# Hybrid layer: window pooling, gated linear attention, cross-attention, gated convolutional feed-forward

A Trainium2 kernel in Tile, and a series of changes to it. Each change is traced through the code, then its result is given.

The kernel runs one layer over 1024 tokens in two blocks of 512: a pooling and gated-linear-attention mixer, cross-attention to 256 memory rows, and a gated feed-forward part computed with Strassen-like half products. Large products use fp32r pairs of a high and a low part, three matmuls each, accumulated in eight PSUM banks split into `psA` (5) and `psB` (3). Most weights pass through one `Stream`, which makes units in the order of `ws.make`; jobs in `plan` take them in that same order, and `fill` and `weave` interleave job steps with other code by a cost budget. Activations, loaded rows and raw early weights share 40 slots of the tag "big", each 4 KiB per partition. Data dependencies between tiles order the engines, and during the start `pin` also keeps loads and weight splits in program order.

## The inputs

The reference program's inputs, by name, type and shape:

~~~text
x: float32 [1, 1024, 1024]
mem: float32 [1, 256, 1024]
norm_mix_w: float32 [1, 1024]
w_in: float32 [1, 1024, 2064]
pool_w: float32 [1, 4, 128, 128]
pool_scale: float32 [1, 512]
gk_w2: float32 [1, 16, 256]
gk_b: float32 [1, 256]
gla_norm_w: float32 [1, 128]
w_out: float32 [1, 1024, 1024]
norm_xattn_w: float32 [1, 1024]
norm_mem_w: float32 [1, 1024]
xattn_wq: float32 [1, 1024, 1024]
xattn_wkv: float32 [1, 1024, 2048]
xattn_wo: float32 [1, 1024, 1024]
norm_ffn_w: float32 [1, 1024]
ffn_w_up: float32 [1, 1024, 5632]
ffn_conv_w: float32 [1, 3, 5632]
ffn_conv_b: float32 [1, 5632]
ffn_w_down: float32 [1, 2816, 1024]
norm_final_w: float32 [1024]
~~~

## The kernel

This version passes the check below.

~~~python
from contextlib import ExitStack
import concourse.bass as bass
import concourse.tile as tile
from concourse import mybir
from concourse.masks import make_identity
from concourse._compat import with_exitstack
F32 = mybir.dt.float32
F32R = mybir.dt.float32r
AF = mybir.ActivationFunctionType
ALU = mybir.AluOpType
AX = mybir.AxisListType
PSUM = bass.MemoryType.PSUM
P = 128
T = 1024
D = 1024
KT = D // P
TB = 512
NB = T // TB
M = 256
DFF = 2816
NF = DFF // P
EPS = 1e-6
WINDOWS = (2, 4, 8, 16)
HALO = 16
HK = KT // 2
OFF_Q, OFF_K, OFF_V, OFF_R = 512, 768, 1024, 1552
class Pair:
    def __init__(self, hi, lo):
        self.hi, self.lo = hi, lo
    def __getitem__(self, idx):
        return Pair(self.hi[idx], self.lo[idx])
@with_exitstack
def hybrid_layer(ctx: ExitStack, tc: tile.TileContext, x, mem, w_in, pool_w, gk_w2, gk_b, w_out, norm_xattn_w,
                 wq, wkv, wo, norm_ffn_w, w_up, w_down, norm_final_w, xT, memT, vecs, out):
    nc = tc.nc
    const = ctx.enter_context(tc.tile_pool(name="const", bufs=1))
    big = ctx.enter_context(tc.tile_pool(name="big", bufs=40))
    wts = ctx.enter_context(tc.tile_pool(name="wts", bufs=4))
    tmp = ctx.enter_context(tc.tile_pool(name="tmp", bufs=6))
    small = ctx.enter_context(tc.tile_pool(name="small", bufs=8))
    first = ExitStack()
    mixc = first.enter_context(tc.tile_pool(name="mixc", bufs=1))
    psA = ctx.enter_context(tc.tile_pool(name="psA", bufs=5, space=PSUM))
    psB = ctx.enter_context(tc.tile_pool(name="psB", bufs=3, space=PSUM))
    pin = tc.keep_in_program_order
    uid = [0]
    turn = [0]
    def nm(s):
        uid[0] += 1
        return f"{s}{uid[0]}"
    def f4(*shape):
        return big.tile([P, *shape], F32, tag="big", name=nm("f"))
    def r4(*shape):
        return big.tile([P, *shape], F32R, tag="big", name=nm("r"))
    def t2(n=528):
        return tmp.tile([P, n], F32, tag="tmp", name=nm("t"))
    def sc(n):
        return small.tile([P, n], F32, tag="small", name=nm("s"))
    def bankA():
        return psA.tile([P, 512], F32, tag="psA", name=nm("pa"))
    def bankB():
        return psB.tile([P, 512], F32, tag="psB", name=nm("pb"))
    def bankU():
        turn[0] += 1
        return (bankA if turn[0] % 8 in (0, 1, 5, 6, 7) else bankB)()
    def mm3(ps, l, r, start, stop):
        nc.tensor.matmul(ps, l.hi, r.hi, start=start, stop=False)
        nc.tensor.matmul(ps, l.hi, r.lo, start=False, stop=False)
        nc.tensor.matmul(ps, l.lo, r.hi, start=False, stop=stop)
    def split(dst, src, scale=None):
        if scale is None:
            nc.scalar.activation(dst.hi, src, AF.Copy)
            nc.vector.tensor_tensor(dst.lo, src, dst.hi.bitcast(F32), ALU.subtract)
        else:
            nc.scalar.activation(dst.hi, src, AF.Copy, scale=scale)
            nc.vector.scalar_tensor_tensor(dst.lo, src, scale, dst.hi.bitcast(F32), ALU.mult, ALU.subtract)
    def cols(src, c0):
        return chunk((src[:, c0:c0 + P].rearrange("(k p) c -> p k c", p=P), KT, P))
    def rows(src, k0, nk, c0, n, roomy=False):
        return chunk((src[k0 * P:(k0 + nk) * P, c0:c0 + n].rearrange("(k p) c -> p k c", p=P), nk, n), roomy)
    def wunit(src, a, b, roomy=False):
        if roomy:
            t = r4(2, a, b)
            w = Pair(t[:, 0], t[:, 1])
        else:
            w = Pair(wts.tile([P, a, b], F32R, tag="whi", name=nm("wh")),
                     wts.tile([P, a, b], F32R, tag="wlo", name=nm("wl")))
        ia = nc.scalar.activation(w.hi, src, AF.Copy)
        ib = nc.vector.tensor_tensor(w.lo, src, w.hi.bitcast(F32), ALU.subtract)
        if starting:
            pin(ia)
            pin(ib)
        return w
    def chunk(spec, lasting=False):
        src, a, b, roomy = *spec, early[0]
        raw = []
        def issue():
            if not raw:
                raw.append(f4(a, b) if roomy else wts.tile([P, a, b], F32, tag="wraw", bufs=2, name=nm("wr")))
                dma(raw[0], src)
        if roomy:
            issues.append(issue)
        def unit(half):
            issue()
            return wunit(raw[0][:, half * (a // 2):(half + 1) * (a // 2), :], a // 2, b, lasting)
        return [lambda: unit(0), lambda: unit(1)]
    early, issues = [False], []
    class Stream:
        AHEAD = 2
        def __init__(self):
            self.make, self.units, self.pos = [], [], 0
        def load(self, upto):
            while len(self.units) < min(upto, len(self.make)):
                self.units.append(self.make[len(self.units)]())
        def take(self, ahead=AHEAD):
            self.load(self.pos + 1 + ahead)
            w, self.units[self.pos] = self.units[self.pos], None
            self.pos += 1
            return w
    ws = Stream()
    starting, pinned = [True], [True]
    class Job:
        def __init__(self, specs, gen):
            self.specs, self.gen, self.done, self.open, self.limit = specs, gen, False, False, None
    plan = []
    def job(specs, gen):
        j = Job(specs, gen)
        for c in specs:
            ws.make.extend(c)
        plan.append(j)
        return j
    def step():
        if not plan or not plan[0].open:
            return None
        j = plan[0]
        if j.limit is not None:
            if j.limit == 0:
                return None
            j.limit -= 1
        if not hasattr(j.gen, "__next__"):
            j.gen = j.gen()
        for cost in j.gen:
            return cost
        j.done = True
        plan.pop(0)
        return 0.0
    def fill(us):
        while us > 0:
            c = step()
            if c is None:
                return
            us -= c
    def finish(j):
        while not j.done:
            plan[0].open, plan[0].limit = True, None
            step()
    def weave(chain):
        for us in chain:
            fill(us)
    def proj_feat(ps, h, n=TB):
        for k in range(KT):
            if k % 4 == 0:
                w = ws.take()
            mm3(ps, w[:, k % 4, :], h.k(k), k == 0, k == KT - 1)
            yield n * 3 / 2400
    def proj_tok(banks, feat, nk, step_k, n):
        for kc in range(0, nk, step_k // 2):
            w = ws.take()
            for i, ps in enumerate(banks):
                for kk in range(step_k // 2):
                    a = feat.k(kc + kk)
                    mm3(ps, a[:, i * P:(i + 1) * P], w[:, kk, :], kc + kk == 0, kc + kk == nk - 1)
                    yield n * 3 / 2400
    class Feat:
        def __init__(self, n, nk=KT):
            self.per = 1024 // n
            self.hi = [r4(self.per, n) for _ in range(nk // self.per)]
            self.lo = [r4(self.per, n) for _ in range(nk // self.per)]
        def k(self, k):
            return Pair(self.hi[k // self.per][:, k % self.per, :], self.lo[k // self.per][:, k % self.per, :])
        def slot(self, k):
            return Pair(self.hi[k // self.per], self.lo[k // self.per])
        def put(self, k0, nk, c0, n, src, scale=None):
            for j in range(0, nk, self.per):
                m = min(self.per, nk)
                t, o = (k0 + j) // self.per, (k0 + j) % self.per
                split(Pair(self.hi[t][:, o:o + m, c0:c0 + n], self.lo[t][:, o:o + m, c0:c0 + n]),
                      src[:, j:j + m, :], scale)
    class Parts:
        def __init__(self, n, *parts):
            self.n, self.parts = n, list(parts)
        def k(self, k):
            return self.parts[k // self.n].k(k % self.n)
        def slot(self, k):
            return self.parts[k // self.n].slot(k % self.n)
        def put(self, k0, nk, *a):
            self.parts[k0 // self.n].put(k0 % self.n, nk, *a)
    ident = const.tile([P, P], F32, name="ident")
    make_identity(nc, ident)
    halfneg = const.tile([P, 4], F32, name="halfneg")
    nc.gpsimd.memset(halfneg, -0.5)
    def dma(dst, src):
        ins = nc.sync.dma_start(out=dst, in_=src)
        if starting or pinned:
            pin(ins)
    def bcast_row(src, q=nc.gpsimd):
        w = f4(D)
        ins = q.dma_start(out=w, in_=src.partition_broadcast(P))
        if starting:
            pin(ins)
        return w
    def load_x(t):
        xt = f4(D)
        dma(xt, x[t * P:(t + 1) * P, :])
        return xt
    def inv_rms(xt, junk):
        ss, rs = sc(1), sc(1)
        nc.scalar.activation(junk, xt, AF.Square, scale=1.0 / 32, accum_out=ss)
        nc.gpsimd.tensor_scalar(ss, ss, EPS, None, ALU.add)
        nc.gpsimd.tensor_tensor(rs, ss, halfneg[:, 0:1], ALU.pow)
        return rs
    def normed(xt, wb, pool=None):
        y = pool.tile([P, D], F32, tag="y", name=nm("y")) if pool else f4(D)
        nc.vector.scalar_tensor_tensor(y, xt, inv_rms(xt, y), wb, ALU.mult, ALU.mult)
        return y
    def put_T(xn, feat, c0):
        pss = []
        for q in range(2):
            ps = bankB()
            for j in range(4):
                nc.tensor.transpose(ps[:, j * P:(j + 1) * P], xn[:, (4 * q + j) * P:(4 * q + j + 1) * P], ident)
            pss.append(ps.rearrange("p (k c) -> p k c", k=4))
            feat.put(4 * q, 4, c0, P, pss[q])
        return pss
    def norm_feat(tiles, wb, feat, lead=6.0):
        ahead = normed(tiles[0](), wb)
        yield lead
        for i in range(len(tiles)):
            xn = ahead
            if i + 1 < len(tiles):
                ahead = normed(tiles[i + 1](), wb)
            put_T(xn, feat, i * P)
            yield 5.0
    hmix = [None, None]
    vv, gl, kf, qf, rr, mixs = ([None, None] for _ in range(6))
    def vg_job(b):
        def gen():
            v = vv[b] = [f4(2, 512), f4(2, 512)]
            g = gl[b] = t2(64).rearrange("p (t c) -> p t c", t=4)
            for half in range(2):
                banks = [bankA() for _ in range(4)]
                yield from proj_tok([ps[:, 0:264] for ps in banks], hmix[b], KT, 4, 264)
                for i, ps in enumerate(banks):
                    vt = v[i // 2][:, i % 2, :]
                    if half == 0:
                        nc.scalar.activation(vt[:, 0:264], ps[:, 0:264], AF.Copy)
                    else:
                        nc.vector.tensor_copy(g[:, i, :], ps[:, 248:264])
                        nc.scalar.activation(vt[:, 264:512], ps[:, 0:248], AF.Copy)
        return job([rows(w_in, kc, 4, OFF_V + half * 264, 264) for half in range(2) for kc in (0, 4)], gen)
    def feat_job(src, c0, nf, h, evac, n=TB):
        def gen():
            for f in range(nf):
                ps = bankA()
                yield from proj_feat(ps[:, 0:n], h(), n)
                evac(f, ps[:, 0:n])
        return job([cols(src, c0 + f * P) for f in range(nf)], gen)
    def kq_job(b, off, dst):
        def evac(f, ps):
            if f == 0:
                dst[b] = f4(2, TB)
            nc.scalar.activation(dst[b][:, f, :], ps, AF.Copy)
        return feat_job(w_in, off, 2, lambda: hmix[b], evac)
    def r_job(b):
        def evac(f, ps):
            if f == 0:
                rr[b] = [f4(2, TB), f4(2, TB)]
            nc.scalar.activation(rr[b][f // 2][:, f % 2, :], ps, AF.Copy)
        return feat_job(w_in, OFF_R, 4, lambda: hmix[b], evac)
    def pool_mm(b, g, pooled):
        ps = bankB()
        nc.tensor.matmul(ps, poolw[:, g, :], pooled[:, 0:TB], start=True, stop=True)
        split(mixs[b].k(g), ps, pscale(g))
    def pool_job(b):
        def gen():
            pend = None
            for g, w in enumerate(WINDOWS):
                ps = bankA()
                yield from proj_feat(ps, hmix[b])
                pt = t2()
                nc.vector.tensor_copy(pt[:, 0:HALO], phalo[:, g, :])
                nc.scalar.activation(pt[:, HALO:], ps, AF.Copy)
                if b + 1 < NB:
                    nc.vector.tensor_copy(phalo[:, g, :], pt[:, TB:])
                s, o = pt, 0
                for j in range(g + 1):
                    d = 1 << j
                    o += d
                    s2 = t2()
                    nc.vector.tensor_tensor(s2[:, o:], s[:, o:], s[:, o - d:TB + HALO - d], ALU.add)
                    s = s2
                pooled = s2 = t2()
                nc.vector.scalar_tensor_tensor(pooled[:, 0:TB], s[:, HALO:], 1.0 / w, pt[:, HALO:], ALU.mult,
                                               ALU.subtract)
                if b == 0:
                    nc.vector.tensor_tensor(pooled[:, 0:w], s[:, HALO:HALO + w], invcnt[:, 0:w], ALU.mult)
                    nc.vector.tensor_tensor(pooled[:, 0:w], pooled[:, 0:w], pt[:, HALO:HALO + w], ALU.subtract)
                if pend:
                    pool_mm(*pend)
                    yield 0.9
                pend = (b, g, pooled)
            pool_mm(*pend)
        return job([cols(w_in, g * P) for g in range(4)], gen)
    xres = [None] * 8
    tiles = [0]
    def tile_job(src, feat, b, c0):
        def gen():
            us = [ws.take(0) for _ in range(8)]
            tiles[0] = 0
            for i in range(4):
                for h in range(2):
                    ps = bankA()
                    for k in range(KT):
                        mm3(ps[:, 0:256], feat().k(k)[:, i * P:(i + 1) * P], us[4 * h + k // 2][:, k % 2, :],
                            k == 0, k == KT - 1)
                        yield 0.32
                    xr = xres[4 * b + i][:, c0 + h * 256:c0 + (h + 1) * 256]
                    nc.vector.tensor_tensor(xr, ps[:, 0:256], xr, ALU.add)
                tiles[0] = i + 1
        return job([rows(src, kc, 4, c0 + h * 256, 256, h == 1) for h in range(2) for kc in (0, 4)], gen)
    def tok_job(src, feat, b, c0, n, reload=False):
        sk = 1024 // n
        def gen():
            banks = [bankA() for _ in range(4)]
            yield from proj_tok([ps[:, 0:n] for ps in banks], feat(), KT, sk, n)
            if reload:
                for i in range(4):
                    xres[4 * b + i] = load_x(4 * b + i)
            for i in range(4):
                xr = xres[4 * b + i][:, c0:c0 + n]
                nc.vector.tensor_tensor(xr, banks[i][:, 0:n], xr, ALU.add)
        return job([rows(src, kc, sk, c0, n) for kc in range(0, KT, sk)], gen)
    att = {}
    def kmem_evac(f, ps):
        if f == 0:
            att["K"] = Feat(M)
        def close():
            k = t2(M)
            nc.vector.tensor_tensor(k, ps, att["rs"], ALU.mult)
            att["K"].put(f, 1, 0, M, k.unsqueeze(1))
        if att["wait"] is None:
            close()
        else:
            att["wait"].append(close)
    def vmem_gen():
        V = att["V"] = [Pair(r4(D), r4(D)) for _ in range(2)]
        for half in range(2):
            banks = [bankA() for _ in range(2)]
            yield from proj_tok(banks, att["m"], KT, 2, 512)
            for i in range(2):
                split(V[i][:, half * 512:(half + 1) * 512], banks[i], att["rsm"][i])
    hx, oo = [None, None], [None, None]
    def q_job(b, hd):
        def evac(f, ps):
            if f == 0:
                att["q", b, hd] = Feat(TB, 2)
            att["q", b, hd].put(f, 1, 0, TB, ps.unsqueeze(1), 0.0625)
        return feat_job(wq, hd * 256, 2, lambda: hx[b], evac)
    J = {}
    early[0] = True
    J["km"] = feat_job(wkv, 0, 8, lambda: att["m"], kmem_evac, M)
    J["vm"] = job([rows(wkv, kc, 2, D + half * 512, 512) for half in range(2) for kc in range(0, KT, 2)], vmem_gen)
    early[0] = False
    for b in range(NB):
        J["vg", b] = vg_job(b)
        J["k", b] = kq_job(b, OFF_K, kf)
        J["q", b] = kq_job(b, OFF_Q, qf)
        J["r", b] = r_job(b)
        J["p", b] = pool_job(b)
        for c0 in (0, 512):
            J["wout", b, c0] = tok_job(w_out, lambda b=b: mixs[b], b, c0, 512, c0 == 0)
    for hd in range(4):
        J["xq", 0, hd] = q_job(0, hd)
    for hd in range(4):
        J["xq", 1, hd] = q_job(1, hd)
        J["wo", 0, hd] = tok_job(wo, lambda: oo[0], 0, hd * 256, 256)
    J["wo", 1, 0] = tok_job(wo, lambda: oo[1], 1, 0, 512)
    J["wo", 1, 512] = tile_job(wo, lambda: oo[1], 1, 512)
    def allow(*keys):
        for k in keys:
            J[k].open = True
    def load_m(i):
        mt = f4(D)
        dma(mt, mem[i * P:(i + 1) * P, :])
        return mt
    vec = const.tile([P, 197], F32, name="vec")
    def wmix(k):
        return vec[:, 181 + k:182 + k]
    def wmem(k):
        return vec[:, 189 + k:190 + k]
    def spread_cols(rs, dst):
        ps = bankB()
        for i, r in enumerate(rs):
            o = t2(P)
            nc.vector.tensor_scalar(o, ident, 0.0, r, ALU.mult, ALU.add)
            nc.tensor.transpose(ps[:, i * P:(i + 1) * P], o, ident)
        nc.scalar.activation(dst, ps[:, 0:P * len(rs)], AF.Copy)
    def by_features(src, c0, n):
        ts = []
        for j in range(0, KT, 1024 // n):
            t = f4(1024 // n, n)
            dma(t, src[j * P:(j + 1024 // n) * P, c0:c0 + n].rearrange("(k p) c -> p k c", p=P))
            ts.append(t)
        return lambda k: ts[k * n // 1024][:, k % (1024 // n), :]
    pin(nc.scalar.dma_start(out=vec, in_=vecs))
    issues[0]()
    mT = by_features(memT, 0, M)
    for k in (1, 2):
        issues[k]()
    mts = [load_m(0)]
    issues[3]()
    mts.append(load_m(1))
    issues[4]()
    xts = [load_x(0)]
    issues[5]()
    xts.append(load_x(1))
    issues[6]()
    xts.append(load_x(2))
    issues[7]()
    xts.append(load_x(3))
    att["m"] = Feat(M)
    for h in range(2):
        ws.load(h + 1)
        for k in range(HK * h, HK * h + HK):
            att["m"].put(k, 1, 0, M, mT(k).unsqueeze(1), wmem(k))
    rsm = att["rsm"] = [inv_rms(t, f4(D)) for t in mts]
    att["rs"], att["wait"] = f4(M), []
    def mix_rows(b, tiles):
        rs = [inv_rms(t(), f4(D)) for t in tiles]
        xb = by_features(xT, b * TB, TB)
        yield 6.0
        rsx = f4(TB)
        spread_cols(rs, rsx)
        yield 2.0
        for k in range(KT):
            t = t2(TB)
            nc.vector.scalar_tensor_tensor(t, xb(k), wmix(k), rsx, ALU.mult, ALU.mult)
            split(hmix[b].k(k), t)
            yield 1.5
    hmix[0] = Feat(TB)
    tm = mixc.tile([P, 130], F32, name="tm")
    pin(nc.gpsimd.memset(tm, 0.0))
    pin(nc.gpsimd.memset(tm[0:64, 0:64], -0.0625))
    pin(nc.gpsimd.memset(tm[64:128, 64:128], 0.0625))
    pin(nc.gpsimd.memset(tm[0:64, 128:129], 0.0625))
    pin(nc.gpsimd.memset(tm[64:128, 129:130], 0.0625))
    nc.gpsimd.affine_select(out=tm[0:64, 0:64], in_=tm[0:64, 0:64], pattern=[[-1, 64]], compare_op=ALU.is_gt,
                            fill=0.0, base=0, channel_multiplier=1)
    nc.gpsimd.affine_select(out=tm[64:128, 64:128], in_=tm[64:128, 64:128], pattern=[[1, 64]],
                            compare_op=ALU.is_ge, fill=0.0, base=0, channel_multiplier=-1)
    invcnt = mixc.tile([P, 16], F32, name="invcnt")
    for t in range(16):
        pin(nc.gpsimd.memset(invcnt[:, t:t + 1], 1.0 / (t + 1)))
    glT = mixc.tile([17, TB], F32, name="glT")
    pin(nc.gpsimd.memset(glT, 1.0))
    qbd = mixc.tile([P, 2, 2, P], F32, name="qbd")
    pin(nc.gpsimd.memset(qbd, 0.0))
    state = mixc.tile([P, 2, P], F32, name="state")
    phalo = mixc.tile([P, 4, HALO], F32, name="phalo")
    pin(nc.gpsimd.memset(phalo, 0.0))
    gkw = mixc.tile([17, 256], F32, name="gkw")
    pin(nc.sync.dma_start(out=gkw[0:16, :], in_=gk_w2))
    pin(nc.sync.dma_start(out=gkw[16:17, :], in_=gk_b.rearrange("(o c) -> o c", o=1)))
    poolw = mixc.tile([P, 4, P], F32, name="poolw")
    pin(nc.sync.dma_start(out=poolw, in_=pool_w.rearrange("g c d -> c g d")))
    def cw(j, f):
        return vec[:, j * 44 + f:j * 44 + f + 1]
    def cb(f):
        return vec[:, 132 + f:133 + f]
    def pscale(g):
        return vec[:, 176 + g:177 + g]
    gnw = vec[:, 180:181]
    def gla(b):
        lg = f4(4, 256)
        ps = bankB()
        for i in range(4):
            nc.tensor.transpose(ps[0:16, i * P:(i + 1) * P], gl[b][:, i, :], ident)
        nc.vector.tensor_copy(glT[0:16, :], ps[0:16, :])
        yield 1.5
        zs = []
        for j in range(2):
            ps = bankB()
            for i in range(2):
                c = 2 * j + i
                nc.tensor.matmul(ps[:, i * 256:(i + 1) * 256], glT[:, c * P:(c + 1) * P], gkw, start=True, stop=True)
            a = t2(512)
            nc.scalar.activation(a, ps, AF.Abs)
            zs.append((ps, a))
        for ps, a in zs:
            nc.scalar.activation(a, a, AF.Exp, scale=-1.0)
        for ps, a in zs:
            nc.scalar.activation(a, a, AF.Ln, bias=1.0)
        for j, (ps, a) in enumerate(zs):
            nc.vector.scalar_tensor_tensor(lg[:, 2 * j:2 * j + 2, :].rearrange("p t c -> p (t c)"), ps, 0.0, a,
                                           ALU.min, ALU.subtract)
        yield 8.0
        v, k, q = vv[b], kf[b], qf[b]
        pend = None
        for c in range(4):
            first = b == 0 and c == 0
            cs = slice(c * P, (c + 1) * P)
            vc = v[c // 2][:, c % 2, :]
            ps = bankB()
            gm = ps[:, 0:260].rearrange("p (h i) -> p h i", h=2)
            for hp in range(2):
                nc.tensor.matmul(gm[:, hp, :], lg[:, c, hp * P:(hp + 1) * P], tm, start=True, stop=True)
            e1 = t2(260).rearrange("p (h i) -> p h i", h=2)
            nc.scalar.activation(e1, gm, AF.Exp)
            kk = t2(512)
            ks = kk[:, 0:256].rearrange("p (h i) -> p h i", h=2)
            kt = kk[:, 256:512]
            nc.scalar.activation(ks, gm[:, :, 0:P], AF.Exp, scale=-1.0)
            qs = qbd
            for hh in range(2):
                ps_ = slice(64 * hh, 64 * hh + 64)
                nc.vector.scalar_tensor_tensor(qs[ps_, :, hh, :], q[ps_, :, cs], 0.125, e1[ps_, :, 0:P],
                                               ALU.mult, ALU.mult)
            nc.vector.tensor_tensor(ks, ks, k[:, :, cs], ALU.mult)
            if not first:
                for hp in range(2):
                    nc.vector.tensor_scalar(state[:, hp, :], state[:, hp, :], e1[:, hp, P:P + 1], None, ALU.mult)
            if pend:
                pend()
            yield 3.5
            ps = bankB()
            for hp in range(2):
                nc.tensor.matmul(ps[:, hp * 256:(hp + 1) * 256], ks[:, hp, :],
                                 qs[:, hp, :, :].rearrange("p h i -> p (h i)"), start=True, stop=True)
            st = t2(512)
            nc.scalar.activation(st, ps, AF.Copy)
            st3 = st.rearrange("p (h i) -> p h i", h=4)
            nc.gpsimd.affine_select(out=st3, in_=st3, pattern=[[0, 4], [1, P]], compare_op=ALU.is_ge, fill=0.0,
                                    base=0, channel_multiplier=-1)
            ps = bankB()
            for hp in range(2):
                nc.tensor.transpose(ps[:, hp * P:(hp + 1) * P], ks[:, hp, :], ident)
            nc.scalar.activation(kt, ps[:, 0:256], AF.Copy)
            yield 3.0
            po = bankB()
            for h in range(4):
                hp, hh = h // 2, h % 2
                o = po[:, h * P:(h + 1) * P]
                nc.tensor.matmul(o, st3[:, h, :], vc[:, h * P:(h + 1) * P], start=True, stop=first)
                if not first:
                    nc.tensor.matmul(o, qs[:, hp, hh, :], state[:, hp, :], start=False, stop=True)
            if not (b == NB - 1 and c == 3):
                ps = bankB()
                kv = ps.rearrange("p (h e) -> p h e", h=2)
                for hp in range(2):
                    nc.tensor.matmul(kv[:, hp, :], kt[:, hp * P:(hp + 1) * P], vc[:, hp * 256:(hp + 1) * 256],
                                     start=True, stop=True)
                for hh in range(2):
                    ps_ = slice(64 * hh, 64 * hh + 64)
                    kvd = kv[ps_, :, hh * P:(hh + 1) * P]
                    if first:
                        nc.vector.tensor_copy(state[ps_, :, :], kvd)
                    else:
                        nc.vector.tensor_tensor(state[ps_, :, :], kvd, state[ps_, :, :], ALU.add)
                for hp in range(2):
                    nc.vector.tensor_scalar(state[:, hp, :], state[:, hp, :], e1[:, hp, P + 1:P + 2], None, ALU.mult)
            on = t2(512)
            on3 = on.rearrange("p (h e) -> p h e", h=4)
            po3 = po.rearrange("p (h e) -> p h e", h=4)
            nc.scalar.activation(on, po, AF.Square)
            ss = sc(4)
            nc.vector.tensor_reduce(ss, on3, AX.X, ALU.add)
            nc.gpsimd.tensor_scalar(ss, ss, 1.0 / P, EPS, ALU.mult, ALU.add)
            rs = sc(4)
            nc.gpsimd.tensor_tensor(rs, ss, halfneg, ALU.pow)
            nc.vector.tensor_tensor(on3, po3, rs.unsqueeze(2).broadcast_to([P, 4, P]), ALU.mult)
            def close(on3=on3, c=c, cs=cs):
                finish(J["r", b])
                if c == 0:
                    for t in rr[b]:
                        nc.scalar.activation(t, t, AF.Silu)
                ps = bankB()
                for h in range(4):
                    nc.tensor.transpose(ps[:, h * P:(h + 1) * P], on3[:, h, :], ident)
                ps3 = ps.rearrange("p (h e) -> p h e", h=4)
                m = t2(512).rearrange("p (h e) -> p h e", h=4)
                for j in range(2):
                    nc.vector.scalar_tensor_tensor(m[:, 2 * j:2 * j + 2, :], ps3[:, 2 * j:2 * j + 2, :], gnw,
                                                   rr[b][j][:, :, cs], ALU.mult, ALU.mult)
                mixs[b].put(4, 4, c * P, P, m)
            pend = close
            yield 3.5
        yield 2.0
        pend()
    starting.clear()
    allow("km", "vm")
    fill(10.5)
    spread_cols(rsm, att["rs"])
    for c in att["wait"]:
        c()
    att["wait"] = None
    weave(mix_rows(0, [lambda i=i: xts[i] for i in range(4)]))
    finish(J["vm"])
    pinned.clear()
    mixs[0] = Feat(TB)
    finish(J["q", 0])
    allow(("r", 0), ("p", 0))
    J["wout", 0, 0].open, J["wout", 0, 0].limit = True, 16
    weave(gla(0))
    finish(J["p", 0])
    J["wout", 0, 0].limit = None
    allow(("wout", 0, 0), ("wout", 0, 512))
    hmix[1] = Feat(TB)
    weave(mix_rows(1, [lambda i=i: load_x(4 + i) for i in range(4)]))
    finish(J["q", 1])
    mixs[1] = Feat(TB)
    allow(("r", 1), ("p", 1))
    wb_x = bcast_row(norm_xattn_w)
    J["wout", 1, 0].open, J["wout", 1, 0].limit = True, 16
    weave(gla(1))
    finish(J["p", 1])
    J["wout", 1, 0].limit = None
    allow(("wout", 1, 0), ("wout", 1, 512))
    hx[0] = Feat(TB)
    weave(norm_feat([lambda i=i: xres[i] for i in range(4)], wb_x, hx[0]))
    def attend(b, hd):
        q, K, V = att["q", b, hd], att["K"], att["V"]
        if hd == 0:
            oo[b] = Parts(2)
        pT = Feat(TB, 2)
        prs = []
        for i in range(2):
            ps = bankB()
            for t in range(2):
                ts_ = slice((2 * i + t) * P, (2 * i + t + 1) * P)
                for kk in range(2):
                    mm3(ps[:, t * M:(t + 1) * M], q.k(kk)[:, ts_], K.k(2 * hd + kk), kk == 0, kk == 1)
            ps3 = ps.rearrange("p (t m) -> p t m", t=2)
            mx = sc(2)
            nc.vector.tensor_reduce(mx, ps3, AX.X, ALU.max, negate=True)
            pr = t2(512)
            sm = sc(2)
            for t in range(2):
                nc.scalar.activation(pr[:, t * M:(t + 1) * M], ps3[:, t, :], AF.Exp,
                                     bias=mx[:, t:t + 1], accum_out=sm[:, t:t + 1])
            rc = sc(2)
            nc.vector.reciprocal(rc, sm)
            for t in range(2):
                nc.vector.tensor_scalar(pr[:, t * M:(t + 1) * M], pr[:, t * M:(t + 1) * M],
                                        rc[:, t:t + 1], None, ALU.mult)
            prs.append(pr)
            yield 2.5 + i
        for i in range(2):
            ps = bankB()
            for mc in range(2):
                for t in range(2):
                    nc.tensor.transpose(ps[:, (2 * mc + t) * P:(2 * mc + t + 1) * P],
                                        prs[i][:, t * M + mc * P:t * M + (mc + 1) * P], ident)
            pT.put(0, 2, 2 * i * P, 2 * P, ps.rearrange("p (j t) -> p j t", j=2))
            yield 1.5 + i
        o = Feat(TB, 2)
        oo[b].parts.append(o)
        for e in range(2):
            f = 2 * hd + e
            ps = bankA()
            for mc in range(2):
                mm3(ps, V[mc][:, f * P:(f + 1) * P], pT.k(mc), mc == 0, mc == 1)
            o.put(e, 1, 0, TB, ps.unsqueeze(1))
    finish(J["wout", 1, 512])
    allow(("xq", 0, 0))
    hx[1] = Feat(TB)
    weave(norm_feat([lambda i=i: xres[4 + i] for i in range(4)], wb_x, hx[1]))
    finish(J["xq", 0, 0])
    for hd in range(4):
        nxt = ("xq", 0, hd + 1) if hd < 3 else ("xq", 1, 0)
        allow(nxt)
        weave(attend(0, hd))
        finish(J[nxt])
    for hd in range(4):
        finish(J["xq", 1, hd])
        allow(("wo", 0, hd))
        weave(attend(1, hd))
    finish(J["wo", 0, 3])
    allow(("wo", 1, 0), ("wo", 1, 512))
    wb_f = bcast_row(norm_ffn_w)
    first.close()
    ypool = ExitStack()
    ybuf = ypool.enter_context(tc.tile_pool(name="ybuf", bufs=2))
    dram = ctx.enter_context(tc.tile_pool(name="dram", bufs=1, space=bass.MemoryType.DRAM))
    XS = [dram.tile([P, D], F32, name=f"xd{t}", tag=f"xd{t}") for t in range(8)]
    def spill(t):
        nc.gpsimd.dma_start(out=XS[t], in_=xres[t])
    def less(dst, a, b):
        nc.vector.tensor_tensor(dst, a, b, ALU.subtract)
    def add(dst, a, b):
        nc.vector.tensor_tensor(dst, a, b, ALU.add)
    def copy(dst, src):
        nc.scalar.activation(dst, src, AF.Copy)
    def quad(t):
        return t.rearrange("p (k c) -> p k c", k=HK)
    class Blocks:
        def __init__(self):
            self.first = Feat(TB)
            self.raw, self.done = {}, {}
        def rows_T(self, xn):
            out = []
            for q in range(2):
                p = bankB()
                for j in range(4):
                    nc.tensor.transpose(p[:, j * P:(j + 1) * P], xn[:, (4 * q + j) * P:(4 * q + j + 1) * P], ident)
                out.append(p)
            return out
        def half0(self, i, xn):
            r = f4(2, 512)
            self.raw["T3", i], self.raw["T4", i] = r[:, 0], r[:, 1]
            for q, p in enumerate(self.rows_T(xn)):
                self.first.put(4 * q, 4, i * P, P, quad(p))
                copy(r[:, q], p)
        def half1(self, i, xn):
            if "T2" not in self.done:
                self.done["T2"] = Feat(TB, HK)
            b12, b22 = self.rows_T(xn)
            r = f4(2, 512)
            self.raw["T1", i], self.raw["B22", i] = r[:, 0], r[:, 1]
            t3, t4, t = self.raw["T3", i], self.raw["T4", i], t2(512)
            less(r[:, 0], b12, t3)
            less(t, b22, r[:, 0])
            self.done["T2"].put(0, HK, i * P, P, quad(t))
            copy(r[:, 1], b22)
            less(t3, t, t3)
            less(t4, t4, t)
        def split(self, *names):
            for n in names:
                self.done[n] = Feat(TB, HK)
                for i in range(4):
                    self.done[n].put(0, HK, i * P, P, quad(self.raw.pop((n, i))))
        def __getitem__(self, n):
            if n in ("B11", "B21"):
                return lambda k: self.first.k(k + HK * (n == "B21"))
            return self.done[n].k
    HB = Blocks()
    def norm0(blocks, wb):
        ahead = normed(xres[0], wb)
        yield 6.0
        for i in range(4):
            xn = ahead
            if i < 3:
                ahead = normed(xres[i + 1], wb)
            blocks.half0(i, xn)
            yield 5.0
    weave(norm0(HB, wb_f))
    for t in range(4):
        spill(t)
    finish(J["wo", 1, 0])
    plan[0].open = True
    for i in range(4):
        while tiles[0] <= i:
            step()
        if i:
            HB.half1(i - 1, xn)
        xn = normed(xres[4 + i], wb_f, ybuf)
        spill(4 + i)
        if i == 2:
            ws.load(ws.pos + 4)
    finish(J["wo", 1, 512])
    ypool.close()
    upp = ExitStack()
    wsum = upp.enter_context(tc.tile_pool(name="wsum", bufs=2))
    def s2():
        return wsum.tile([P, 512], F32, tag="wsum", name=nm("ws"))
    NPRE = 3
    KH = NF // 2
    raws = [1]
    G = [dram.tile([P, 2, TB], F32, name=f"gd{f}", tag=f"gd{f}") for f in range(NF)]
    def padd(dst, a, b):
        nc.gpsimd.tensor_tensor(dst, a, b, ALU.add)
    def mm3c(ps, l, r, start, stop):
        kw = dict(skip_group_check=True)
        nc.tensor.matmul(ps, l.hi, r.hi, start=start, stop=False, **kw)
        nc.tensor.matmul(ps, l.hi, r.lo, start=False, stop=False, **kw)
        nc.tensor.matmul(ps, l.lo, r.hi, start=False, stop=stop, **kw)
    def product(ps, B, fresh):
        w = ws.take()
        for k in range(HK):
            mm3c(ps, w[:, k, :], B(k), fresh and k == 0, k == HK - 1)
            yield 0.7
    def raw_up(f, i):
        raws[0] += 1
        pool, tag, bufs = (wsum, "wraw3", 1) if raws[0] % 3 == 0 else (wts, "wraw", 2)
        t = pool.tile([P, KT, P], F32, tag=tag, bufs=bufs, name=nm("wr"))
        c0 = (i * NF + f) * P
        dma(t, w_up[:, c0:c0 + P].rearrange("(k p) c -> p k c", p=P))
        return t[:, 0:HK, :], t[:, HK:KT, :]
    def up_units(f, part):
        st = {}
        q = nc.vector if f < 2 else nc.gpsimd
        def v4():
            return s2().rearrange("p (k c) -> p k c", k=HK)
        def u1():
            st[11], st[12] = raw_up(f, 0)
            return wunit(st[11], HK, P)
        def u6():
            if 11 not in st:
                st[11], st[12] = raw_up(f, 0)
            st[21], st[22] = raw_up(f, 1)
            st[1], st[2] = v4(), v4()
            q.tensor_tensor(st[1], st[21], st[22], ALU.add)
            q.tensor_tensor(st[2], st[1], st[11], ALU.subtract)
            return wunit(st[2], HK, P)
        def u7():
            st[3] = v4()
            q.tensor_tensor(st[3], st[11], st[21], ALU.subtract)
            return wunit(st[3], HK, P)
        def u3():
            q.tensor_tensor(st[2], st[12], st[2], ALU.subtract)
            return wunit(st[2], HK, P)
        head = [u1, lambda: wunit(st[12], HK, P)]
        tail = [u6, lambda: wunit(st[1], HK, P), u7, u3, lambda: wunit(st[22], HK, P)]
        return {"pre": head, "post": tail, "all": head + tail}[part]
    begun = {}
    def up_pre(f):
        def gen():
            x, z = bankA(), bankA() if f < 2 else bankB()
            yield from product(x, HB["B11"], True)
            yield from product(z, HB["B21"], True)
            begun[f] = x, z
        return job([up_units(f, "pre")], gen)
    def conv(u, f):
        c = f4(2, TB)
        u, v = (t.rearrange("p b t -> p (b t)") for t in (u, c))
        nc.scalar.activation(v, u, AF.Identity, bias=cb(f), scale=cw(2, f))
        nc.vector.scalar_tensor_tensor(v[:, 1:], u[:, 0:T - 1], cw(1, f), v[:, 1:], ALU.mult, ALU.add)
        nc.vector.scalar_tensor_tensor(v[:, 2:], u[:, 0:T - 2], cw(0, f), v[:, 2:], ALU.mult, ALU.add)
        return c
    def up(f):
        pre = f < NPRE
        def gen():
            if pre:
                x, z = begun.pop(f)
            else:
                x = bankU()
                yield from product(x, HB["B11"], True)
            sa, ug = f4(2, TB), f4(2, TB)
            copy(sa[:, 0, :], x)
            if not pre:
                z = bankU()
                yield from product(z, HB["B21"], True)
            add(ug[:, 0, :], z, sa[:, 0, :])
            yield from product(x, HB["T2"], False)
            copy(sa[:, 1, :], x)
            if f == NF - 1:
                down_ahead(4)
            y = bankB() if f in (0, 2) else bankA() if f == 1 else bankU()
            yield from product(y, HB["T1"], True)
            sb, uv = f4(2, TB), f4(2, TB)
            copy(sb[:, 1, :], y)
            yield from product(x, HB["T3"], False)
            copy(sb[:, 0, :], x)
            padd(uv[:, 1, :], sb[:, 0, :], sb[:, 1, :])
            yield from product(y, HB["B22"], False)
            add(ug[:, 1, :], y, sa[:, 1, :])
            cg = conv(ug, f)
            yield from product(x, HB["T4"], False)
            copy(uv[:, 0, :], x)
            cv = conv(uv, NF + f)
            nc.scalar.activation(cg, cg, AF.Silu)
            nc.vector.tensor_tensor(cg, cg, cv, ALU.mult)
            dma(G[f], cg)
        return job([up_units(f, "post" if pre else "all")], gen)
    R = [None] * 8
    a1, a2 = [None] * KH, [None] * KH
    wd = w_down.rearrange("(h k p) c -> k p h c", h=2, p=P)
    count = [0]
    spare = []
    def raw_down(src, r):
        count[0] += 1
        if spare and count[0] % 2:
            t = spare[0].tile([P, 2, 512], F32, tag="draw", name=nm("wr"))
        else:
            t = wts.tile([P, 2, 512], F32, tag="wraw", bufs=2, name=nm("wr"))
        dma(t, src.rearrange("p (a c) -> p a c", a=2) if r else src)
        return t[:, 0, :], t[:, 1, :]
    nunit = [0]
    def unit(src):
        if nunit[0] % 12 < 4:
            w = Pair(wts.tile([P, 512], F32R, tag="whi", name=nm("wh")),
                     wts.tile([P, 512], F32R, tag="wlo", name=nm("wl")))
        else:
            t = r4(2, 512)
            w = Pair(t[:, 0, :], t[:, 1, :])
        nunit[0] += 1
        split(w, src)
        return w
    def units15(k):
        g1, g2 = a1[k], a2[k] = f4(2, TB), f4(2, TB)
        dma(g1, G[k])
        b11, b12 = raw_down(wd[k, :, 0, :], True)
        dma(g2, G[KH + k])
        yield unit(g1[:, 0, :]), unit(b11)
        less(b12, b12, b11)
        s1 = t2(512)
        add(s1, g1[:, 1, :], g2[:, 1, :])
        less(g1[:, 1, :], g1[:, 0, :], g1[:, 1, :])
        yield unit(s1), unit(b12)
        less(g1[:, 0, :], g2[:, 1, :], g1[:, 1, :])
    def units63(k):
        g1, g2 = a1[k], a2[k]
        b11, b12 = raw_down(wd[k, :, 0, :], True)
        b22, s4 = t2(512), t2(512)
        dma(b22, wd[k, :, 1, 512:1024])
        less(b12, b22, b12)
        add(b12, b12, b11)
        less(s4, g2[:, 0, :], g1[:, 0, :])
        six = unit(g1[:, 0, :]), unit(b12)
        nc.scalar.activation(g1[:, 0, :], b12, AF.Copy)
        yield six
        yield unit(s4), unit(b22)
    def units72(k):
        g1, g2 = a1[k], a2[k]
        b11, b21 = raw_down(wd[k, :, :, 0:512], False)
        less(b11, g1[:, 0, :], b11)
        less(g1[:, 0, :], b21, g1[:, 0, :])
        yield unit(g1[:, 1, :]), unit(b11)
        yield unit(g2[:, 0, :]), unit(b21)
    def units4(k):
        yield unit(a2[k][:, 1, :]), unit(a1[k][:, 0, :])
    feed = (u for us in (units15, units63, units72, units4) for k in range(KH) for u in us(k))
    ready = []
    def down_ahead(n):
        while len(ready) < n:
            ready.append(next(feed, None))
    def take():
        down_ahead(5)
        return ready.pop(0)
    LAST = 4
    def down():
        def banks():
            return [bankU() for _ in range(4)]
        def run(ps, fresh, stop):
            a, b = take()
            for t in range(4):
                mm3c(ps[t], a[:, t * P:(t + 1) * P], b, fresh, stop)
                yield 0.7
        def both(U, V, fu, fv, beside=None):
            for k in range(KH):
                yield from run(U, fu and k == 0, k == KH - 1)
                yield from run(V, fv and k == 0, k == KH - 1)
                if beside and k < 8:
                    beside(k)
        lo, hi = slice(0, 512), slice(512, D)
        def onto(t0, hs, ps):
            for t in range(4):
                add(R[t0 + t][:, hs], ps[t], R[t0 + t][:, hs])
        def residual(t):
            hs, r = (lo, hi)[t // 4], t2(512)
            dma(r, XS[t][:, hs])
            add(R[t][:, hs], R[t][:, hs], r)
        X, Y = banks(), banks()
        yield from both(X, Y, True, True)
        for t in range(8):
            R[t] = f4(D)
        for t in range(4):
            copy(R[t][:, lo], X[t])
        for t in range(4):
            copy(R[4 + t][:, hi], Y[t])
        for t in range(8):
            hs = (hi, lo)[t // 4]
            dma(R[t][:, hs], XS[t][:, hs])
        yield from both(X, Y, False, False)
        onto(0, hi, X)
        onto(0, hi, Y)
        turn[0] += 4
        Z = banks()
        wb = bcast_row(norm_final_w)
        yield from both(X, Z, False, True, residual)
        onto(4, hi, X)
        onto(0, lo, Z)
        sq = [sc(2) for _ in range(4)]
        for k in range(KH - LAST):
            yield from run(X, False, False)
            if k < 4:
                nc.sync.dma_start(out=out[k * P:(k + 1) * P, :], in_=normed(R[k], wb))
                y, r = t2(512), R[4 + k][:, hi]
                nc.scalar.activation(y, r, AF.Square, scale=1.0 / 32, accum_out=sq[k][:, 1:2])
                nc.vector.tensor_scalar(sq[k][:, 1:2], sq[k][:, 1:2], EPS, None, ALU.add)
                nc.vector.tensor_tensor(r, r, wb[:, hi], ALU.mult)
        last = [take() for _ in range(LAST)]
        for t in range(4):
            for i, (a, b) in enumerate(last):
                mm3c(X[t], a[:, t * P:(t + 1) * P], b, False, i == LAST - 1)
                yield 0.7
            s, rs = t2(512), sc(1)
            r, rh = R[4 + t][:, lo], R[4 + t][:, hi]
            add(r, X[t], r)
            nc.scalar.activation(s, r, AF.Square, scale=1.0 / 32, accum_out=sq[t][:, 0:1])
            nc.vector.tensor_tensor(r, r, wb[:, lo], ALU.mult)
            nc.gpsimd.tensor_tensor(rs, sq[t][:, 0:1], sq[t][:, 1:2], ALU.add)
            nc.gpsimd.tensor_tensor(rs, rs, halfneg[:, 0:1], ALU.pow)
            nc.vector.tensor_scalar(r, r, rs, None, ALU.mult)
            nc.scalar.activation(rh, rh, AF.Copy, scale=rs)
            for q, h, hs in ((nc.sync, r, lo), (nc.scalar, rh, hi)):
                q.dma_start(out=out[(4 + t) * P:(5 + t) * P, hs], in_=h)
    for f in range(NPRE):
        up_pre(f)
    for f in range(NF):
        up(f)
    plan[0].open = True
    fill(5.0)
    ws.load(ws.pos + 3)
    HB.half1(3, xn)
    while len(plan) > NF:
        finish(plan[0])
    HB.split("T1", "T3", "B22", "T4")
    for j in list(plan):
        finish(j)
    upp.close()
    spare.append(ctx.enter_context(tc.tile_pool(name="draw", bufs=2)))
    job([], down)
    finish(plan[0])
_INS = ["x", "mem", "w_in", "pool_w", "gk_w2", "gk_b", "w_out", "norm_xattn_w", "xattn_wq", "xattn_wkv", "xattn_wo",
        "norm_ffn_w", "ffn_w_up", "ffn_w_down", "norm_final_w", "xT", "memT", "vecs"]
def kernel(**inputs):
    import numpy as _np
    import concourse.bacc as _bacc
    from concourse.bass_utils import run_bass_kernel_spmd as _run
    nc = _bacc.Bacc("TRN2", target_bir_lowering=False, num_devices=1)
    given = {k: _np.asarray(v) if k == "norm_final_w" else _np.asarray(v)[0] for k, v in inputs.items()}
    given["xT"], given["memT"] = given["x"].T, given["mem"].T
    given["vecs"] = _np.concatenate([given[k].reshape(-1, P).T for k in (
        "ffn_conv_w", "ffn_conv_b", "pool_scale", "gla_norm_w", "norm_mix_w", "norm_mem_w")], axis=1)
    arrays, args = {}, []
    for name in _INS:
        a = _np.ascontiguousarray(given[name])
        arrays[f"in_{name}_dram"] = a
        args.append(nc.dram_tensor(f"in_{name}_dram", a.shape, mybir.dt.from_np(a.dtype), kind="ExternalInput").ap())
    args.append(nc.dram_tensor("out_0_dram", (T, D), F32, kind="ExternalOutput").ap())
    with tile.TileContext(nc) as tc:
        hybrid_layer(tc, *args)
    r = _run(nc, [arrays], core_ids=[0])
    return r.results[0]["out_0_dram"].reshape(1, T, D)
~~~

## The check

Each version is built for the chip and then run in the instruction-level simulator with its race detector on. The run must end, and the outputs must be finite and agree with the reference within bounds. A version can fail by a data race (a PSUM bank conflict among them), a semaphore race, a deadlock, NaN or inf, wrong values, a read of memory that it has not written, or a refusal by the build. The simulator fills memory that was never written with NaN and refuses most reads of bytes that still belong to an earlier tile. Tile gives a tile its slot at its first write; tiles of one tag take their slots in the order in which the code first writes them, while other ready work may be reordered; a deadlock over slots is found when the kernel is built.

## Change 1, to the kernel above

~~~diff
--- before.py
+++ after.py
@@ -30,7 +30,7 @@
     def __getitem__(self, idx):
         return Pair(self.hi[idx], self.lo[idx])
 @with_exitstack
-def hybrid_layer(ctx: ExitStack, tc: tile.TileContext, x, mem, w_in, pool_w, gk_w2, gk_b, w_out, norm_xattn_w,
+def hybrid_layer(ctx: ExitStack, tc: tile.TileContext, x, mem, norm_mix_w, w_in, pool_w, gk_w2, gk_b, w_out, norm_xattn_w,
                  wq, wkv, wo, norm_ffn_w, w_up, w_down, norm_final_w, xT, memT, vecs, out):
     nc = tc.nc
     const = ctx.enter_context(tc.tile_pool(name="const", bufs=1))
@@ -332,10 +332,10 @@
         sk = 1024 // n
         def gen():
             banks = [bankA() for _ in range(4)]
-            yield from proj_tok([ps[:, 0:n] for ps in banks], feat(), KT, sk, n)
             if reload:
                 for i in range(4):
                     xres[4 * b + i] = load_x(4 * b + i)
+            yield from proj_tok([ps[:, 0:n] for ps in banks], feat(), KT, sk, n)
             for i in range(4):
                 xr = xres[4 * b + i][:, c0:c0 + n]
                 nc.vector.tensor_tensor(xr, banks[i][:, 0:n], xr, ALU.add)
@@ -344,14 +344,9 @@
     def kmem_evac(f, ps):
         if f == 0:
             att["K"] = Feat(M)
-        def close():
-            k = t2(M)
-            nc.vector.tensor_tensor(k, ps, att["rs"], ALU.mult)
-            att["K"].put(f, 1, 0, M, k.unsqueeze(1))
-        if att["wait"] is None:
-            close()
-        else:
-            att["wait"].append(close)
+        k = t2(M)
+        nc.vector.tensor_tensor(k, ps, att["rs"], ALU.mult)
+        att["K"].put(f, 1, 0, M, k.unsqueeze(1))
     def vmem_gen():
         V = att["V"] = [Pair(r4(D), r4(D)) for _ in range(2)]
         for half in range(2):
@@ -368,8 +363,8 @@
         return feat_job(wq, hd * 256, 2, lambda: hx[b], evac)
     J = {}
     early[0] = True
+    J["vm"] = job([rows(wkv, kc, 2, D + half * 512, 512) for half in range(2) for kc in range(0, KT, 2)], vmem_gen)
     J["km"] = feat_job(wkv, 0, 8, lambda: att["m"], kmem_evac, M)
-    J["vm"] = job([rows(wkv, kc, 2, D + half * 512, 512) for half in range(2) for kc in range(0, KT, 2)], vmem_gen)
     early[0] = False
     for b in range(NB):
         J["vg", b] = vg_job(b)
@@ -415,26 +410,26 @@
     pin(nc.scalar.dma_start(out=vec, in_=vecs))
     issues[0]()
     mT = by_features(memT, 0, M)
-    for k in (1, 2):
-        issues[k]()
+    issues[1]()
+    issues[2]()
     mts = [load_m(0)]
     issues[3]()
     mts.append(load_m(1))
     issues[4]()
     xts = [load_x(0)]
     issues[5]()
-    xts.append(load_x(1))
-    issues[6]()
-    xts.append(load_x(2))
-    issues[7]()
-    xts.append(load_x(3))
+    wb_mix = bcast_row(norm_mix_w, nc.sync)
+    for i in (6, 7, 8):
+        xts.append(load_x(i - 5))
+        issues[i]()
     att["m"] = Feat(M)
-    for h in range(2):
-        ws.load(h + 1)
-        for k in range(HK * h, HK * h + HK):
-            att["m"].put(k, 1, 0, M, mT(k).unsqueeze(1), wmem(k))
+    ws.load(1)
+    for k in range(KT):
+        att["m"].put(k, 1, 0, M, mT(k).unsqueeze(1), wmem(k))
+        if k in (1, 4):
+            ws.load(2 + k // 4)
     rsm = att["rsm"] = [inv_rms(t, f4(D)) for t in mts]
-    att["rs"], att["wait"] = f4(M), []
+    att["rs"] = f4(M)
     def mix_rows(b, tiles):
         rs = [inv_rms(t(), f4(D)) for t in tiles]
         xb = by_features(xT, b * TB, TB)
@@ -597,14 +592,13 @@
         yield 2.0
         pend()
     starting.clear()
-    allow("km", "vm")
-    fill(10.5)
+    allow("vm", "km")
+    fill(12.0)
+    weave(norm_feat([lambda i=i: xts[i] for i in range(4)], wb_mix, hmix[0], 3.0))
+    finish(J["vm"])
+    fill(2.0)
     spread_cols(rsm, att["rs"])
-    for c in att["wait"]:
-        c()
-    att["wait"] = None
-    weave(mix_rows(0, [lambda i=i: xts[i] for i in range(4)]))
-    finish(J["vm"])
+    finish(J["km"])
     pinned.clear()
     mixs[0] = Feat(TB)
     finish(J["q", 0])
@@ -774,7 +768,7 @@
         return wsum.tile([P, 512], F32, tag="wsum", name=nm("ws"))
     NPRE = 3
     KH = NF // 2
-    raws = [1]
+    raws = [0]
     G = [dram.tile([P, 2, TB], F32, name=f"gd{f}", tag=f"gd{f}") for f in range(NF)]
     def padd(dst, a, b):
         nc.gpsimd.tensor_tensor(dst, a, b, ALU.add)
@@ -1021,7 +1015,7 @@
     spare.append(ctx.enter_context(tc.tile_pool(name="draw", bufs=2)))
     job([], down)
     finish(plan[0])
-_INS = ["x", "mem", "w_in", "pool_w", "gk_w2", "gk_b", "w_out", "norm_xattn_w", "xattn_wq", "xattn_wkv", "xattn_wo",
+_INS = ["x", "mem", "norm_mix_w", "w_in", "pool_w", "gk_w2", "gk_b", "w_out", "norm_xattn_w", "xattn_wq", "xattn_wkv", "xattn_wo",
         "norm_ffn_w", "ffn_w_up", "ffn_w_down", "norm_final_w", "xT", "memT", "vecs"]
 def kernel(**inputs):
     import numpy as _np
~~~

This change runs the V projection before the K projection with direct K evacuation, builds `hmix[0]` by `norm_feat` with a `wb_mix` row, and moves some loads and the `raws` start. Two things are to be checked: whether `spread_cols` writes `att["rs"]` before any `kmem_evac` reads it, and whether the "big" tiles, with `wb_mix` and the earlier `load_x` reloads, get slots without a cycle of waits.

`plan` holds V and then K, and `allow("vm", "km")` opens both. V has 32 steps of 0.64. `fill(12.0)` spends 19 of them, the lead of 3.0 spends 5, and the first 5.0 of `norm_feat` spends 8. In the second 5.0, `step` pops V and goes on into K, whose steps cost 0.32. That fill holds 16 of them, and the ninth runs `kmem_evac` for feature 0, which traces `nc.vector.tensor_tensor(k, ps, att["rs"], ALU.mult)`. The two later 5.0 fills and `fill(2.0)` bring K to 55 steps and six evacuations.

`att["rs"] = f4(M)` only makes the tile. Its one writer, `spread_cols(rsm, att["rs"])`, stands after all of these. At the read the tile has had no first write, so the bytes read still belong to an earlier "big" tile. On a chip K would be scaled by stale bytes as well.

The slots are no obstacle: the start holds no more than 36 of 40, and the reload follows `pool_job` in `plan`, when the 8 tiles of `hmix[0]` have no reader left.

Verdict: it reads memory that it has not written, or goes out of bounds.

Result: the version read memory that it had not written, or went out of bounds.

~~~text
RuntimeError: Attempt to read data for sbuf tensor f35_168 (id: 43) accessed memory that's potentially conflicting with
  - f11_108 (line 52, id: 19)
~~~

## Change 2, to the kernel above

This one passes the check and is taken as given; a later change starts from it.

~~~diff
--- before.py
+++ after.py
@@ -30,7 +30,8 @@
     def __getitem__(self, idx):
         return Pair(self.hi[idx], self.lo[idx])
 @with_exitstack
-def hybrid_layer(ctx: ExitStack, tc: tile.TileContext, x, mem, w_in, pool_w, gk_w2, gk_b, w_out, norm_xattn_w,
+def hybrid_layer(ctx: ExitStack, tc: tile.TileContext, x, mem, norm_mix_w, w_in,
+                 pool_w, gk_w2, gk_b, w_out, norm_xattn_w,
                  wq, wkv, wo, norm_ffn_w, w_up, w_down, norm_final_w, xT, memT, vecs, out):
     nc = tc.nc
     const = ctx.enter_context(tc.tile_pool(name="const", bufs=1))
@@ -332,10 +333,10 @@
         sk = 1024 // n
         def gen():
             banks = [bankA() for _ in range(4)]
-            yield from proj_tok([ps[:, 0:n] for ps in banks], feat(), KT, sk, n)
             if reload:
                 for i in range(4):
                     xres[4 * b + i] = load_x(4 * b + i)
+            yield from proj_tok([ps[:, 0:n] for ps in banks], feat(), KT, sk, n)
             for i in range(4):
                 xr = xres[4 * b + i][:, c0:c0 + n]
                 nc.vector.tensor_tensor(xr, banks[i][:, 0:n], xr, ALU.add)
@@ -344,14 +345,9 @@
     def kmem_evac(f, ps):
         if f == 0:
             att["K"] = Feat(M)
-        def close():
-            k = t2(M)
-            nc.vector.tensor_tensor(k, ps, att["rs"], ALU.mult)
-            att["K"].put(f, 1, 0, M, k.unsqueeze(1))
-        if att["wait"] is None:
-            close()
-        else:
-            att["wait"].append(close)
+        k = t2(M)
+        nc.vector.tensor_tensor(k, ps, att["rs"], ALU.mult)
+        att["K"].put(f, 1, 0, M, k.unsqueeze(1))
     def vmem_gen():
         V = att["V"] = [Pair(r4(D), r4(D)) for _ in range(2)]
         for half in range(2):
@@ -368,8 +364,8 @@
         return feat_job(wq, hd * 256, 2, lambda: hx[b], evac)
     J = {}
     early[0] = True
+    J["vm"] = job([rows(wkv, kc, 2, D + half * 512, 512) for half in range(2) for kc in range(0, KT, 2)], vmem_gen)
     J["km"] = feat_job(wkv, 0, 8, lambda: att["m"], kmem_evac, M)
-    J["vm"] = job([rows(wkv, kc, 2, D + half * 512, 512) for half in range(2) for kc in range(0, KT, 2)], vmem_gen)
     early[0] = False
     for b in range(NB):
         J["vg", b] = vg_job(b)
@@ -415,26 +411,26 @@
     pin(nc.scalar.dma_start(out=vec, in_=vecs))
     issues[0]()
     mT = by_features(memT, 0, M)
-    for k in (1, 2):
-        issues[k]()
+    issues[1]()
+    issues[2]()
     mts = [load_m(0)]
     issues[3]()
     mts.append(load_m(1))
     issues[4]()
     xts = [load_x(0)]
     issues[5]()
-    xts.append(load_x(1))
-    issues[6]()
-    xts.append(load_x(2))
-    issues[7]()
-    xts.append(load_x(3))
+    wb_mix = bcast_row(norm_mix_w, nc.sync)
+    for i in (6, 7, 8):
+        xts.append(load_x(i - 5))
+        issues[i]()
     att["m"] = Feat(M)
-    for h in range(2):
-        ws.load(h + 1)
-        for k in range(HK * h, HK * h + HK):
-            att["m"].put(k, 1, 0, M, mT(k).unsqueeze(1), wmem(k))
+    ws.load(1)
+    for k in range(KT):
+        att["m"].put(k, 1, 0, M, mT(k).unsqueeze(1), wmem(k))
+        if k in (1, 4):
+            ws.load(2 + k // 4)
     rsm = att["rsm"] = [inv_rms(t, f4(D)) for t in mts]
-    att["rs"], att["wait"] = f4(M), []
+    att["rs"] = f4(M)
     def mix_rows(b, tiles):
         rs = [inv_rms(t(), f4(D)) for t in tiles]
         xb = by_features(xT, b * TB, TB)
@@ -597,14 +593,14 @@
         yield 2.0
         pend()
     starting.clear()
-    allow("km", "vm")
-    fill(10.5)
+    allow("vm")
+    fill(12.0)
+    weave(norm_feat([lambda i=i: xts[i] for i in range(4)], wb_mix, hmix[0], 3.0))
+    finish(J["vm"])
+    allow("km")
+    fill(2.0)
     spread_cols(rsm, att["rs"])
-    for c in att["wait"]:
-        c()
-    att["wait"] = None
-    weave(mix_rows(0, [lambda i=i: xts[i] for i in range(4)]))
-    finish(J["vm"])
+    finish(J["km"])
     pinned.clear()
     mixs[0] = Feat(TB)
     finish(J["q", 0])
@@ -615,7 +611,7 @@
     J["wout", 0, 0].limit = None
     allow(("wout", 0, 0), ("wout", 0, 512))
     hmix[1] = Feat(TB)
-    weave(mix_rows(1, [lambda i=i: load_x(4 + i) for i in range(4)]))
+    weave(norm_feat([lambda i=i: load_x(4 + i) for i in range(4)], wb_mix, hmix[1]))
     finish(J["q", 1])
     mixs[1] = Feat(TB)
     allow(("r", 1), ("p", 1))
@@ -1021,7 +1017,8 @@
     spare.append(ctx.enter_context(tc.tile_pool(name="draw", bufs=2)))
     job([], down)
     finish(plan[0])
-_INS = ["x", "mem", "w_in", "pool_w", "gk_w2", "gk_b", "w_out", "norm_xattn_w", "xattn_wq", "xattn_wkv", "xattn_wo",
+_INS = ["x", "mem", "norm_mix_w", "w_in",
+        "pool_w", "gk_w2", "gk_b", "w_out", "norm_xattn_w", "xattn_wq", "xattn_wkv", "xattn_wo",
         "norm_ffn_w", "ffn_w_up", "ffn_w_down", "norm_final_w", "xT", "memT", "vecs"]
 def kernel(**inputs):
     import numpy as _np
~~~

## Change 3, on top of change 2

This one passes the check and is taken as given; a later change starts from it.

~~~diff
--- before.py
+++ after.py
@@ -611,7 +611,7 @@
     J["wout", 0, 0].limit = None
     allow(("wout", 0, 0), ("wout", 0, 512))
     hmix[1] = Feat(TB)
-    weave(norm_feat([lambda i=i: load_x(4 + i) for i in range(4)], wb_mix, hmix[1]))
+    weave(mix_rows(1, [lambda i=i: load_x(4 + i) for i in range(4)]))
     finish(J["q", 1])
     mixs[1] = Feat(TB)
     allow(("r", 1), ("p", 1))
@@ -770,7 +770,7 @@
         return wsum.tile([P, 512], F32, tag="wsum", name=nm("ws"))
     NPRE = 3
     KH = NF // 2
-    raws = [1]
+    raws = [0]
     G = [dram.tile([P, 2, TB], F32, name=f"gd{f}", tag=f"gd{f}") for f in range(NF)]
     def padd(dst, a, b):
         nc.gpsimd.tensor_tensor(dst, a, b, ALU.add)
~~~

## Change 4, on top of change 3

~~~diff
--- before.py
+++ after.py
@@ -30,8 +30,7 @@
     def __getitem__(self, idx):
         return Pair(self.hi[idx], self.lo[idx])
 @with_exitstack
-def hybrid_layer(ctx: ExitStack, tc: tile.TileContext, x, mem, norm_mix_w, w_in,
-                 pool_w, gk_w2, gk_b, w_out, norm_xattn_w,
+def hybrid_layer(ctx: ExitStack, tc: tile.TileContext, x, mem, norm_mix_w, w_in, pool_w, gk_w2, gk_b, w_out, norm_xattn_w,
                  wq, wkv, wo, norm_ffn_w, w_up, w_down, norm_final_w, xT, memT, vecs, out):
     nc = tc.nc
     const = ctx.enter_context(tc.tile_pool(name="const", bufs=1))
@@ -597,7 +596,6 @@
     fill(12.0)
     weave(norm_feat([lambda i=i: xts[i] for i in range(4)], wb_mix, hmix[0], 3.0))
     finish(J["vm"])
-    allow("km")
     fill(2.0)
     spread_cols(rsm, att["rs"])
     finish(J["km"])
@@ -1017,8 +1015,7 @@
     spare.append(ctx.enter_context(tc.tile_pool(name="draw", bufs=2)))
     job([], down)
     finish(plan[0])
-_INS = ["x", "mem", "norm_mix_w", "w_in",
-        "pool_w", "gk_w2", "gk_b", "w_out", "norm_xattn_w", "xattn_wq", "xattn_wkv", "xattn_wo",
+_INS = ["x", "mem", "norm_mix_w", "w_in", "pool_w", "gk_w2", "gk_b", "w_out", "norm_xattn_w", "xattn_wq", "xattn_wkv", "xattn_wo",
         "norm_ffn_w", "ffn_w_up", "ffn_w_down", "norm_final_w", "xT", "memT", "vecs"]
 def kernel(**inputs):
     import numpy as _np
~~~

This change removes `allow("km")` after `finish(J["vm"])` and rejoins the wrapped lines of the signature and of `_INS`. Two things are to be checked: whether `J["km"]` still runs to its end before later jobs and `attend` need its results, and whether `spread_cols` writes `att["rs"]` before the first `kmem_evac` multiplies by it.

`J["km"]` stands behind V in `plan`. V's 32 steps end inside `fill(12.0)` (19), the lead of 3.0 (5) and the first 5.0 (8); the next `step` pops V, and the one after finds K with `open` False and returns None. `fill(2.0)` meets the same closed job and traces nothing. `finish(J["km"])` loops `while not j.done` and sets `plan[0].open, plan[0].limit = True, None` on each trip, so all 8 features of 8 steps run and take the 16 units of K's 8 `cols` chunks. `J["vg", 0]` then begins at its own first unit, and `att["K"]` is complete long before `attend` reads it.

`spread_cols(rsm, att["rs"])` stands directly before `finish(J["km"])`, and no step of K is traced ahead of it. All eight multiplies in `kmem_evac` therefore follow the write in the code and depend on it.

The rejoined lines keep `mem`, `norm_mix_w`, `w_in`, `pool_w` in the same order in the signature and in `_INS`, so each argument reaches its own parameter.

Verdict: it passes the check.

Result: the version passed the check.

## Change 5, to the kernel above

~~~diff
--- before.py
+++ after.py
@@ -344,14 +344,9 @@
     def kmem_evac(f, ps):
         if f == 0:
             att["K"] = Feat(M)
-        def close():
-            k = t2(M)
-            nc.vector.tensor_tensor(k, ps, att["rs"], ALU.mult)
-            att["K"].put(f, 1, 0, M, k.unsqueeze(1))
-        if att["wait"] is None:
-            close()
-        else:
-            att["wait"].append(close)
+        k = t2(M)
+        nc.vector.tensor_tensor(k, ps, att["rs"], ALU.mult)
+        att["K"].put(f, 1, 0, M, k.unsqueeze(1))
     def vmem_gen():
         V = att["V"] = [Pair(r4(D), r4(D)) for _ in range(2)]
         for half in range(2):
@@ -417,24 +412,18 @@
     mT = by_features(memT, 0, M)
     for k in (1, 2):
         issues[k]()
-    mts = [load_m(0)]
-    issues[3]()
-    mts.append(load_m(1))
-    issues[4]()
-    xts = [load_x(0)]
-    issues[5]()
-    xts.append(load_x(1))
-    issues[6]()
-    xts.append(load_x(2))
-    issues[7]()
-    xts.append(load_x(3))
     att["m"] = Feat(M)
     for h in range(2):
         ws.load(h + 1)
         for k in range(HK * h, HK * h + HK):
             att["m"].put(k, 1, 0, M, mT(k).unsqueeze(1), wmem(k))
+    mts = [load_m(0), load_m(1)]
+    issues[3]()
+    xts = [load_x(0), load_x(1)]
+    issues[4]()
+    xts += [load_x(2), load_x(3)]
     rsm = att["rsm"] = [inv_rms(t, f4(D)) for t in mts]
-    att["rs"], att["wait"] = f4(M), []
+    att["rs"] = f4(M)
     def mix_rows(b, tiles):
         rs = [inv_rms(t(), f4(D)) for t in tiles]
         xb = by_features(xT, b * TB, TB)
@@ -598,11 +587,8 @@
         pend()
     starting.clear()
     allow("km", "vm")
-    fill(10.5)
+    fill(2.5)
     spread_cols(rsm, att["rs"])
-    for c in att["wait"]:
-        c()
-    att["wait"] = None
     weave(mix_rows(0, [lambda i=i: xts[i] for i in range(4)]))
     finish(J["vm"])
     pinned.clear()
~~~

This change evacuates K directly in `kmem_evac`, moves the `mem` and `x` loads after the `att["m"]` writes, issues fewer weight chunks up front, and shortens the first fill to 2.5. Two things are to be checked: whether the "big" tiles in their new first-write order get slots without a cycle of waits, and whether `fill(2.5)` stops before any `kmem_evac` reads `att["rs"]`.

Up to `rsm` the "big" tiles first written are 5 raw chunks, 2 of `mT`, 4 of `att["m"]`, 2 `mts`, 4 `xts` and 2 scratch tiles: 19, so no load waits for a slot. A later raw is issued by `unit` itself, and since units are made in order, raw 5 comes only after both units of raws 0 to 4. `mT` has no reader after the `put` loop, and `mts` none after `rsm`. Counting 5 raws, `att["m"]` 4, K 4, V 4, `att["rs"]` 1, `xts` 4, one scratch tile, `xb` 4, `rsx` 1 and `hmix[0]` 8 as live together gives 36 of 40. Every release needs only readers that stand earlier in the code, so no circle of waits forms.

K is first in `plan`, and a step of `proj_feat` with `n` 256 costs 256 * 3 / 2400 = 0.32. After seven steps `fill(2.5)` has 0.26 left, and the eighth ends it. Feature 0 yields exactly eight times, so `kmem_evac` would run in the ninth step. `spread_cols(rsm, att["rs"])` is the next line, and every multiply by `att["rs"]` is traced after it.

Verdict: it passes the check.

Result: the version passed the check.
